# Two-block transformer with parallel mixing branches and mixture of experts

A Trainium2 kernel in Tile, and a series of changes to it. Each change is traced through the code, then its result is given.

The kernel carries 512 tokens of 1024 features as four 128-token tiles in `self.h`, through blocks of parallel mixing branches and a feed-forward part or a mixture of experts. Many matmul operands are split into a high and a low float32r half, and `mm3` adds three of their products in PSUM; ScalarE and VectorE move the sums to SBUF. `merge` interleaves generator chains in the code by cost over weight, and `pipeline` emits, in step s, stage 2 of item s-2, stage 1 of item s-1 and stage 0 of item s. A `Lane` names tags in an SBUF and a PSUM pool, each with a fixed number of buffers. Semaphores follow from the tracked reads and writes, and a new tile of a full tag waits until every access to an older one is done.

## The inputs

The reference program's inputs, by name, type and shape:

~~~text
x: float32 [1, 512, 1024]
positions: int32 [1, 512]
ln_in_g: float32 [1024]
ln_in_b: float32 [1024]
w_in: float32 [2, 1024, 2496]
w_sc_conv: float32 [2, 3, 256]
w_gla_a_up: float32 [2, 2, 16, 128]
b_gla_a: float32 [2, 2, 128]
g_gla_head: float32 [2, 256]
g_mla_q: float32 [2, 256]
w_mla_uq: float32 [2, 256, 384]
g_mla_kv: float32 [2, 128]
w_mla_ukv: float32 [2, 128, 512]
w_cfm_dw: float32 [2, 31, 256]
g_cfm_ln: float32 [2, 256]
b_cfm_ln: float32 [2, 256]
g_branch: float32 [2, 1024]
w_out: float32 [2, 1024, 1024]
ln1_g: float32 [2, 1024]
ln1_b: float32 [2, 1024]
w_ffn_up: float32 [2, 1024, 5632]
w_ffn_dw: float32 [2, 3, 5632]
w_ffn_down: float32 [2, 2816, 1024]
ln2_g: float32 [2, 1024]
ln2_b: float32 [2, 1024]
mem_2: float32 [1, 256, 1024]
positions_2: int32 [1, 512]
w_in_2: float32 [2, 1024, 6216]
b_in_2: float32 [2, 6216]
pool_w_2: float32 [2, 4, 128, 128]
pool_scale_2: float32 [2, 512]
w_mem_kv_2: float32 [2, 1024, 1024]
w_br_2: float32 [2, 3, 512, 1024]
w_out_2: float32 [2, 1024, 1024]
ln1_g_2: float32 [2, 1024]
ln1_b_2: float32 [2, 1024]
w_router_2: float32 [1024, 16]
router_bias_2: float32 [16]
w1_2: float32 [2, 16, 1024, 512]
w3_2: float32 [2, 16, 1024, 512]
w2_2: float32 [2, 16, 512, 1024]
ln2_g_2: float32 [2, 1024]
ln2_b_2: float32 [2, 1024]
~~~

## The kernel

This version passes the check below. Parts that the changes do not touch are left out, as marked.

~~~python
import itertools
import math
from contextlib import ExitStack, contextmanager
import numpy as np
import concourse.bass as bass
import concourse.tile as tile
from concourse import mybir
from concourse.bass import ds
F32 = mybir.dt.float32
FR = mybir.dt.float32r
I32 = mybir.dt.int32
U8 = mybir.dt.uint8
AF = mybir.ActivationFunctionType
OP = mybir.AluOpType
AX = mybir.AxisListType
PSUM = bass.MemoryType.PSUM
DRAM = bass.MemoryType.DRAM
S = 512
D = 1024
NT = 4
EPS = 1e-5
ALPHA = math.sqrt(2.0)
FF = 2816
FT = 22
FFN_PARTS = (6, 4, 4, 4, 4)
NE = 16
NEG = -1.0e30
WIDE = 4
EXTRA = 8
# ... lines 30 to 36 left out
def tok_units(w, c, kp):
    blk = w[kp * 256:(kp + 1) * 256, c * 512:(c + 1) * 512]
    return blk.reshape(2, 128, 512).transpose(1, 0, 2).reshape(128, 1024)
def stack(units):
    return np.stack(units)
def cols(v):
    return v.reshape(-1, 128).T
def rng(a, n):
    return list(range(a, a + n))
def layout(i):
    A = {}
# ... lines 48 to 168 left out
def shape_constants():
# ... lines 170 to 183 left out
    r[64:96, 0] = np.tile(inv1, 2)
    r[96:, 0] = np.tile(inv1, 2)
# ... lines 186 to 188 left out
    r[:, 3] = np.tile(inv2, 4)
    r[:, 4] = math.pi / 2
    r[:, 5] = np.tile(np.repeat(np.float32([-1, 1]), 32), 2)
# ... lines 192 to 201 left out
    return c
def merge(*chains):
    live = [[g, float(total), 0.0] for g, total in chains]
    while live:
        for c in sorted(live, key=lambda c: c[2] / c[1]):
            try:
                cost = next(c[0])
            except StopIteration:
                live.remove(c)
                break
            if cost is not None:
                c[2] += cost
                break
def pipeline(n, *stages):
    k = len(stages)
    for step in range(n + k - 1):
        for s in reversed(range(k)):
            if 0 <= step - s < n:
                stages[s](step - s)
        yield 1.0
class Lane:
    def __init__(self, net, name, ps=0, w=0, v=0):
        self.net, self.name, self.np, self.nw, self.nv = net, name, ps, w, v
        self.pp, self.ps = net.pp, net.ps
    def tile(self, shape, dt, tag, bufs):
        net = self.net
        return self.pp.tile(list(shape), dt, tag=self.name + tag, bufs=bufs, name=net.nm(self.name + tag))
    def P(self, shape=(128, 512), bufs=None):
        net = self.net
        return self.ps.tile(list(shape), F32, tag=self.name + "P", bufs=bufs or self.np, name=net.nm(self.name + "P"))
    def w(self, shape=(128, 512), dt=F32):
        return self.tile(shape, dt, "w", self.nw)
    def v(self, shape=(128, 256), dt=F32):
        return self.tile(shape, dt, "v", self.nv)
    def s(self, shape, dt=F32):
        n = int(np.prod(shape[1:]))
        return self.tile(shape, dt, *(("s16", 12) if n <= 16 else ("s64", 4)))
    def d(self):
        return self.tile((128, 128), F32, "d", 2)
class Net:
    def __init__(self, tc, A, out, ctx, dump=None):
        self.tc, self.nc, self.A, self.out, self.ctx = tc, tc.nc, A, out, ctx
        self.dump = (lambda n, a: dump(self, n, a)) if dump else (lambda *a: None)
        P = lambda name, bufs, **k: ctx.enter_context(tc.tile_pool(name=name, bufs=bufs, **k))
# ... lines 246 to 254 left out
        self.ones = self.cst.tile([128, 128], F32, name="ones")
        nc.vector.memset(self.ones, 1.0)
        self.rc = self.const("rconst", 8)
        self.mhalf = self.cst.tile([128, 4], F32, name="mhalf")
        nc.vector.memset(self.mhalf, -0.5)
    @contextmanager
    def part(self, name):
        outer = getattr(self, "pp", None)
        with self.tc.tile_pool(name=name, bufs=1, reuse_waits="tile") as self.pp:
# ... lines 264 to 266 left out
    def phase(self, name):
        with self.part(name), self.tc.tile_pool(name=name + "_ps", bufs=1, space=PSUM, reuse_waits="tile") as self.ps:
            yield
    def const(self, name, w, pool=None):
        t = (pool or self.cst).tile([128, w], F32, name="c_" + name)
        self.nc.sync.dma_start(t, self.A[name])
        return t
    def nm(self, s):
        self.n += 1
        return f"{s}_{self.n}"
    def g8(self, dt=F32, shape=(128, 4, 512)):
        return self.g8p.tile(list(shape), dt, tag="g8", name=self.nm("g"))
    def new_h(self):
        a, b = self.g8(shape=(128, 2, D)), self.g8(shape=(128, 2, D))
        self.h = [a[:, 0], a[:, 1], b[:, 0], b[:, 1]]
    def row(self, L, name, n):
# ... lines 283 to 285 left out
        return t
    def mm3(self, ps, a, b, start, stop):
        mm = self.nc.tensor.matmul
        mm(ps, a[0], b[0], start=start, stop=False)
        mm(ps, a[0], b[1], start=False, stop=False)
        mm(ps, a[1], b[0], start=False, stop=stop)
    def split(self, hi, lo, src):
        self.nc.scalar.copy(hi, src)
        self.nc.vector.tensor_tensor(out=lo, in0=src, in1=hi.bitcast(F32), op=OP.subtract)
# ... lines 295 to 317 left out
    def stream(self, name):
        return Stream(self, self.A[name])
    def ln_rows(self, i):
        gb = self.g8(shape=(128, 2, D))
        src = self.A["ln_rows"]
        self.nc.sync.dma_start(gb, bass.AP(tensor=src.tensor, offset=src.offset + 2 * i * D,
                                           ap=[[0, 128], [1, 2 * D]]))
        return gb
    def new_x(self):
        return [self.g8(FR) for _ in range(2)], [self.g8(FR) for _ in range(2)]
    def ln_norm(self, L, t, gb, spill=None):
        nc = self.nc
        z = self.h[t]
        st = L.s([128, 2, 6])
        for c in range(2):
            nc.vector.bn_stats(st[:, c, :], z[:, c * 512:(c + 1) * 512])
        mv = L.s([128, 2])
        nc.vector.bn_aggr(mv, st)
        r = self.rsqrt(L, mv[:, 1:2], 1)
        nm = L.s([128, 1])
        nc.vector.scalar_tensor_tensor(nm, mv[:, 0:1], -1.0, r, op0=OP.mult, op1=OP.mult)
        for c in range(2):
            cs = slice(c * 512, c * 512 + 512)
            tmp = L.w()
            if c == 1:
                nc.scalar.activation(tmp, z[:, cs], AF.Identity, bias=nm, scale=r)
                nc.vector.tensor_tensor(out=tmp, in0=tmp, in1=gb[:, 0, cs], op=OP.mult)
                nc.gpsimd.tensor_tensor(out=z[:, cs], in0=tmp, in1=gb[:, 1, cs], op=OP.add)
            else:
                nc.vector.scalar_tensor_tensor(tmp, z[:, cs], mv[:, 0:1], gb[:, 0, cs], op0=OP.subtract, op1=OP.mult)
                nc.vector.scalar_tensor_tensor(z[:, cs], tmp, r, gb[:, 1, cs], op0=OP.mult, op1=OP.add)
        if spill is not None:
            nc.scalar.dma_start(out=spill[t * 128:(t + 1) * 128, :], in_=z)
    def to_feat(self, L, t, x):
        nc = self.nc
        z = self.h[t]
        c = slice(t * 128, (t + 1) * 128)
        for half in range(2):
            ps = L.P((128, 4, 128))
            for j in range(4):
                k = half * 4 + j
                nc.tensor.transpose(ps[:, j, :], z[:, k * 128:(k + 1) * 128], self.ident)
            self.split(x[0][half][:, :, c], x[1][half][:, :, c], ps)
# ... lines 361 to 364 left out
    def leave(self, t, x):
        h = list(self.h)
        def turn(L):
            keep, self.h = self.h, h
            self.to_feat(L, t, x)
            self.h = keep
        self.late.append(turn)
    def xk(self, x, k, c=slice(None)):
        return x[0][k // 4][:, k % 4, c], x[1][k // 4][:, k % 4, c]
    def fm(self, L, u, x):
# ... lines 375 to 388 left out
    def tokmaj(self, L, st, x, use):
        us = [st.next() for _ in range(4)]
        for t in range(NT):
# ... lines 392 to 397 left out
            yield 1
    def tokpart(self, L, st, lhs, kt, first):
        for c in range(2):
            ps = [L.P() for _ in range(NT)]
# ... lines 402 to 408 left out
            for t in range(NT):
                self.add_h(t, c, ps[t], first)
    def tokfinal(self, L, st, lhs, kt, first, done, turn=None):
        us = [[st.next() for _ in range(kt // 2)] for _ in range(2)]
        for t in range(NT):
            for c in range(2):
                ps = L.P()
                for k in range(kt):
                    u = us[c][k // 2]
                    self.mm3(ps, lhs(k, t), tuple(a[:, (k % 2) * 512:(k % 2 + 1) * 512] for a in u),
                             k == 0, k == kt - 1)
                self.add_h(t, c, ps, first)
            done(t)
            if turn is not None and t > 1:
                turn(t - 2)
# ... lines 424 to 436 left out
    def feat_rsqrt(self, L, sq, n):
        nc = self.nc
        r = self.feat_r(L, sq, n)
        R = L.P()
# ... lines 441 to 477 left out
    def start(self, plain=False):
        with self.phase("start"):
            L = Lane(self, "L", ps=4, w=6)
# ... lines 481 to 486 left out
            self.hd = self.dram.tile([S, D], F32, name=self.nm("hd"))
# ... lines 488 to 497 left out
    def reload(self):
        self.new_h()
        for t in range(NT):
            self.nc.sync.dma_start(self.h[t], self.hd[t * 128:(t + 1) * 128, :])
    def block1_consts(self):
        nc = self.nc
        with self.phase("c1"):
            L = Lane(self, "L", w=8)
            t = self.g8(F32, (128, 7, 128))
            nc.sync.dma_start(t, self.A["gmask"])
            self.gmask = self.blk.tile([128, 7, 128], U8, name="gmask")
            nc.vector.tensor_copy(self.gmask, t)
            self.trig = self.blk.tile([128, S], F32, name="trig1")
            self.angles(L, "pos", 0, 1, 2, self.trig)
    def mixers(self, l, x):
        with self.phase(f"mix{l}"):
            return self.mixers_(l, x)
    def mixers_(self, l, x):
        nc = self.nc
        ve, ac = nc.vector, nc.scalar
        A = Lane(self, "A", ps=2)
        G = Lane(self, "G", ps=2, w=5, v=11)
        M = Lane(self, "M", ps=2, w=7, v=5)
        C = Lane(self, "C", w=4)
        C.P = A.P
        LN = Lane(self, "N", w=2)
        LN.P = G.P
        V = self.pp.tile([128, 85], F32, tag="vec", bufs=1, name=self.nm("vec"))
# ... lines 526 to 531 left out
        wu = self.pp.tile([32, 256], F32, tag="wu", bufs=1, name=self.nm("wu"))
# ... lines 533 to 573 left out
        def pad():
            return self.pp.tile([128, S + 30], F32, tag="pad", bufs=3, name=self.nm("pad"))
# ... lines 576 to 615 left out
        def convolutions():
            yield from projections()
            y = branch(0)
            rs[0] = self.feat_r(C, [self.square(C, a) for a in ya], 256)
            for c in range(2):
                self.put(y[:, c], y[:, 2 + c], ya[c], g_br[:, c:c + 1])
            yield 1
            u = []
            for c in range(2):
                acc = self.pp.tile([128, S], F32, tag="cacc", bufs=2, name=self.nm("cacc"))
                ve.tensor_scalar(acc, ubs[c][:, 0:S], w_dw[:, 31 * c:31 * c + 1], None, op0=OP.mult)
                for j in range(1, 31):
                    ve.scalar_tensor_tensor(acc, ubs[c][:, j:j + S], w_dw[:, 31 * c + j:31 * c + j + 1], acc,
                                            op0=OP.mult, op1=OP.add)
                    if j % 10 == 0:
                        yield 0.5
                u.append(acc)
            P = C.P()
            for c in range(2):
                nc.tensor.matmul(P, self.ones, u[c], start=c == 0, stop=c == 1)
            sq = []
            for c in range(2):
                ve.scalar_tensor_tensor(u[c], P, -1.0 / 256, u[c], op0=OP.mult, op1=OP.add)
                sq.append(self.square(C, u[c]))
            yield 1
            R = self.feat_rsqrt(C, sq, 256)
            y = branch(3)
            for c in range(2):
                ve.scalar_tensor_tensor(u[c], u[c], g_cl[:, c:c + 1], R, op0=OP.mult, op1=OP.mult)
                ve.tensor_scalar(u[c], u[c], b_cl[:, c:c + 1], None, op0=OP.add)
                th = C.w()
                ac.activation(th, u[c], AF.Tanh, scale=0.5)
                ve.scalar_tensor_tensor(u[c], th, 1.0, u[c], op0=OP.add, op1=OP.mult)
                ve.tensor_scalar(u[c], u[c], 0.5, None, op0=OP.mult)
                self.put(y[:, c], y[:, 2 + c], u[c], g_br[:, 6 + c:7 + c])
            yield 1
            rs[3] = self.feat_r(C, [self.square(C, a) for a in u], 256)
            yield 1
            self.reload()
            for t in range(NT):
                ac.activation(self.h[t], self.h[t], AF.Copy, scale=ALPHA)
            us = [[ost.next() for _ in range(2)] for _ in range(2)]
            for t in range(NT):
                self.out_part(A, us, t, (0, 3), ys, lambda i: rs[i][:, t:t + 1])
                yield 5.2
            ready.add("out")
        def linear():
            ATd, far = yield from self.gla_scores(G, q, k, dec)
            while "values" not in ready:
                yield None
            ss = []
            for t in range(NT):
                yield from self.gla_out(G, t, ATd, far, gv, gm)
                q2, sq = G.v(), G.s([128, 1])
                ac.activation(q2, gm[t], AF.Square, accum_out=sq)
                rs[1, t] = self.rsqrt(G, sq, 1, scale=1.0 / 256)
            y = branch(1)
            for t in range(NT):
                ps = G.P((128, 2, 128))
                for c in range(2):
                    nc.tensor.transpose(ps[:, c], gm[t][:, c * 128:(c + 1) * 128], self.ident)
                ts = slice(t * 128, t * 128 + 128)
                for c in range(2):
                    self.put(y[:, c, ts], y[:, 2 + c, ts], ps[:, c], g_br[:, 2 + c:3 + c])
                yield 0.5
            ready.add("linear")
        def attended(t, O):
            y = ys[2] if t else branch(2)
            ts = slice(t * 128, t * 128 + 128)
            sq = M.v((128, 2, 128))
            ac.activation(sq, O, AF.Square)
            ps = M.P((128, 1))
            for c in range(2):
                nc.tensor.matmul(ps, sq[:, c], self.ones[:, 0:1], start=c == 0, stop=c == 1)
            rs[2, t] = self.rsqrt(M, ps, 1, scale=1.0 / 256)
            for c in range(2):
                self.put(y[:, c, ts], y[:, 2 + c, ts], O[:, c], g_br[:, 4 + c:5 + c])
            ready.add(("attention", t))
        def output():
            while "out" not in ready:
                yield None
            us = [[ost.next() for _ in range(2)] for _ in range(2)]
            gb.append(self.ln_rows(1 + 2 * l))
            for t in range(NT):
                while "linear" not in ready or ("attention", t) not in ready:
                    yield None
                self.out_part(A, us, t, (1, 2), ys, lambda i: rs[i, t])
                self.ln_norm(LN, t, gb[0])
                if t == 0:
                    nx.append(self.new_x())
                else:
                    self.to_feat(LN, t - 1, nx[0])
                yield 5.2
            self.leave(3, nx[0])
        ost = self.stream(f"wout{l}")
        merge((linear(), 56), (self.mla(M, wm, cq, ckv, kr, g_q, g_kv, attended), 44), (convolutions(), 80),
              (output(), 20))
        return nx[0]
    def out_part(self, L, us, t, pair, ys, r):
        for c in range(2):
            z = self.h[t][:, c * 512:(c + 1) * 512]
            for i, b in enumerate(pair):
                ps = L.P()
                for k in range(2):
                    lhs = tuple(ys[b][:, j + k, t * 128:(t + 1) * 128] for j in (0, 2))
                    self.mm3(ps, lhs, tuple(a[:, k * 512:(k + 1) * 512] for a in us[c][i]), k == 0, k == 1)
                self.nc.vector.scalar_tensor_tensor(z, ps, r(b), z, op0=OP.mult, op1=OP.add)
    def put(self, hi, lo, src, g):
        self.nc.scalar.activation(hi, src, AF.Copy, scale=g)
        self.nc.vector.scalar_tensor_tensor(lo, src, g, hi.bitcast(F32), op0=OP.mult, op1=OP.subtract)
    def gla_scores(self, L, q, k, dec):
        nc = self.nc
        ve, ac, po = nc.vector, nc.scalar, nc.gpsimd
        T = 1.0 / 16.0
        fs_bp = self.g8()
        FP, BS, FS, BP = dec[:, 0], dec[:, 1], fs_bp[:, 0], fs_bp[:, 1]
        FP2, BS2 = dec[:, 2], dec[:, 3]
        FS2, BP2 = fs_bp[:, 2], fs_bp[:, 3]
        ATd = self.g8()
        hw = lambda a, m: a.rearrange("p (n h m) -> p n h m", h=2, m=m)
        def diag(Q, K, lv):
            for h in range(4):
                ps = L.P((128, NT, 128))
                r = slice(32 * h, 32 * h + 32)
                for t in range(NT):
                    nc.tensor.matmul(ps[:, t, :], K[r, t * 128:(t + 1) * 128], Q[r, t * 128:(t + 1) * 128],
                                     start=True, stop=True, tile_position=(32 * h, 0))
                dst = ATd[:, h, :].rearrange("p (t x) -> p t x", t=NT)
                if lv is None:
                    ac.copy(dst, ps)
                else:
                    ve.copy_predicated(dst, self.gmask[:, lv:lv + 1, :].to_broadcast([128, NT, 128]), ps)
# ... lines 748 to 751 left out
        while m < S:
            if m < 128:
                Q, K = L.w(), L.w()
            else:
# ... lines 756 to 758 left out
                Q, K = qk[:, 2 * i], qk[:, 2 * i + 1]
# ... lines 760 to 768 left out
            else:
                K = k
# ... lines 771 to 800 left out
    def gla_out(self, L, t, ATd, far, gv, gm):
# ... lines 802 to 806 left out
        for h in range(4):
            r = slice(32 * h, 32 * h + 32)
            ps = L.P((128, 384))
            for i, s in enumerate(ss_t):
                _, Q, K = far[min(i, 1)]
# ... lines 812 to 841 left out
    def mla(self, L, wm, cq, ckv, kr, g_q, g_kv, attended):
        nc = self.nc
        ve, ac = nc.vector, nc.scalar
        R = self.feat_rsqrt(L, [self.square(L, a) for a in cq], 256)
# ... lines 846 to 848 left out
        R = self.feat_rsqrt(L, [self.square(L, ckv)], 128)
        ve.scalar_tensor_tensor(ckv, ckv, g_kv, R, op0=OP.mult, op1=OP.mult)
        yield 1
        Q, K = self.g8(), self.g8()
        T = self.trig
        v = []
        for t in range(NT):
            ps = L.P((128, 256))
            nc.tensor.matmul(ps, ckv[:, t * 128:(t + 1) * 128], wm[:, 1, 256:512], start=True, stop=True)
            vt = L.v()
            ac.copy(vt, ps)
            v.append(vt)
        yield 1
        def queries(h):
            ps = L.P()
            for k in range(2):
                o = (2 * h + k) * 128
                nc.tensor.matmul(ps, wm[:, 0, o:o + 128], cq[k], start=k == 0, stop=k == 1)
            ac.copy(Q[0:64, h], ps[0:64])
            tmp = L.w()
            ve.tensor_tensor(out=Q[64:96, h], in0=ps[64:96], in1=T[64:96], op=OP.mult)
            ve.tensor_tensor(out=tmp[64:96], in0=ps[96:128], in1=T[96:128], op=OP.mult)
            ve.tensor_tensor(out=Q[64:96, h], in0=Q[64:96, h], in1=tmp[64:96], op=OP.add)
        def keys(h):
            ps = L.P()
            nc.tensor.matmul(ps, wm[:, 1, h * 64:h * 64 + 128], ckv, start=True, stop=True)
            for j in range(2):
                ac.copy(K[0:64, h + j], ps[64 * j:64 * j + 64])
                nc.gpsimd.tensor_copy(K[64:96, h + j], kr[64:96])
        for h in (0, 2):
            keys(h)
# ... lines 880 to 883 left out
        PP, PT, O = {}, {}, {}
        def scores(i):
            t, h = divmod(i, 4)
            ps = L.P()
            nc.tensor.matmul(ps, Q[0:96, h, t * 128:(t + 1) * 128], K[0:96, h], start=True, stop=True)
            PP[i] = L.w()
            mx = L.s([128, 1])
            ve.reduce_max(out=mx, in_=ps, axis=AX.X)
            r = self.softmax(L, ps, mx, 96 ** -0.5, PP[i])
            ve.tensor_scalar(PP[i], PP[i], r, None, op0=OP.mult)
        def turn(i):
            pt = self.ps.tile([128, 4, 128], F32, tag="T", bufs=1, name=self.nm("T"))
            for j in range(4):
                nc.tensor.transpose(pt[:, j, :], PP[i][:, j * 128:(j + 1) * 128], self.ident)
            PT[i] = L.w((128, 4, 128))
            ac.copy(PT[i], pt)
        def attend(i):
            t, h = divmod(i, 4)
            if h == 0:
                O[t] = self.ps.tile([128, 2, 128], F32, tag="O", bufs=1, name=self.nm("O"))
            if h % 2 == 0:
                return
            for j in range(4):
                for b in range(2):
                    c = (h - 1 + b) * 64
                    nc.tensor.matmul(O[t][64 * b:64 * b + 64, h // 2], v[j][:, c:c + 64], PT[i - 1 + b][:, j, :],
                                     start=j == 0, stop=j == 3, tile_position=(0, 64 * b))
            if h == 3:
                attended(t, O[t])
        for _ in pipeline(16, scores, turn, attend):
            yield 2.2
    def ffn(self, l, x):
        with self.phase(f"ffn{l}"):
            return self.ffn_(l, x)
    def ffn_(self, l, x):
        nc = self.nc
        ve, ac = nc.vector, nc.scalar
        A = Lane(self, "A", ps=4, w=8)
        B = Lane(self, "B", ps=4, w=3)
        V = self.pp.tile([128, 132], F32, tag="vec", bufs=1, name=self.nm("vec"))
# ... lines 924 to 927 left out
        for part, n in enumerate(FFN_PARTS):
            hid = []
            for m in range(m0, m0 + n):
# ... lines 931 to 951 left out
                self.split(hid[-1][0], hid[-1][1], th)
            lhs = lambda k, t: tuple(a[:, t * 128:(t + 1) * 128] for a in hid[k])
            if part < len(FFN_PARTS) - 1:
                self.tokpart(B, dn, lhs, n, part == 0)
            else:
                gb = self.ln_rows(2 + 2 * l)
                nx = self.new_x()
                self.hd = self.dram.tile([S, D], F32, name=self.nm("hd"))
# ... lines 960 to 965 left out
    def block2_consts(self):
        nc = self.nc
        with self.phase("c2"):
            L = Lane(self, "L", w=8)
# ... lines 970 to 972 left out
            self.tri, self.one_r = (self.blk.tile([128, 128], FR, name=n) for n in ("tri_r", "one_r"))
# ... lines 974 to 979 left out
            self.wr = [self.blk.tile([128, 8, 16], FR, name=f"wr{i}") for i in range(2)]
            self.split(self.wr[0], self.wr[1], wr.rearrange("p (k e) -> p k e", k=8))
            self.rb = self.blk.tile([128, 16], F32, name="rb")
            src = self.A["rbias"]
            nc.sync.dma_start(self.rb, bass.AP(tensor=src.tensor, offset=src.offset, ap=[[0, 128], [1, 16]]))
            self.rank = self.blk.tile([128, 2, 4], F32, name="rank")
            for j in range(2):
                nc.vector.tensor_scalar(self.rank[:, j], self.iota[:, 0:4], float(j - 3), None, op0=OP.add)
            self.ahead = [self.blk.tile([128, 16, 4 + i], F32, name=f"ahead{i}") for i in (1, 2, 3)]
            for a in self.ahead:
                nc.vector.memset(a, 0.0)
            self.dp1 = self.blk.tile([128, 8], F32, name="dp1")
            for j in range(8):
                nc.vector.tensor_scalar(self.dp1[:, j:j + 1], self.rc[:, 6:7], float(128 * j + 1), None, op0=OP.add)
            self.cos2 = self.blk.tile([128, S], F32, name="cos2")
            self.sin2 = self.blk.tile([128, S], F32, name="sin2")
            self.angles(L, "pos2", 3, 4, None, self.cos2)
            self.angles(L, "pos2", 3, None, 5, self.sin2)
            self.xd = self.dram.tile([S, D], F32, name="xd")
            self.yd = self.dram.tile([2 * S, D], F32, name="yd")
# ... lines 1000 to 1012 left out
    def mixing_(self, l, x):
        nc = self.nc
        ve, ac = nc.vector, nc.scalar
        A = Lane(self, "A", ps=2)
        B = Lane(self, "B", ps=1, w=6)
        I = Lane(self, "I", ps=3, w=4)
        I.Ps = I.P
        V = self.pp.tile([128, 49], F32, tag="vec", bufs=1, name=self.nm("vec"))
        nc.sync.dma_start(V, self.A[f"xvec{l}"])
        bias = lambda i: V[:, i:i + 1]
        hb = self.pp.tile([128, 24], F32, tag="hb", bufs=1, name=self.nm("hb"))
        ve.tensor_scalar(hb, V[:, 21:45], 0.5, None, op0=OP.mult)
        kept = lambda tag, n=512: self.pp.tile([128, n], F32, tag=tag, bufs=1, name=self.nm(tag))
# ... lines 1026 to 1043 left out
        iw = self.pp.tile([128, NT, 8], F32, tag="iw", bufs=1, name=self.nm("iw"))
# ... lines 1045 to 1066 left out
        with self.part(f"xmem{l}"):
            H = Lane(self, "H", w=4, v=6)
            H.P = I.P
            merge((self.index(I, iq, ik2, iw, mb), 8), (projections(), 12),
                  (self.memory(H, kv, queries, bm), 18))
        acc = [self.g8(), self.g8()]
        bst, gst = self.stream(f"wbr{l}"), self.stream(f"xgate{l}")
        bd = [self.pp.tile([128, NT, S], FR, tag="bd%d" % i, bufs=1, name=self.nm("bd")) for i in range(2)]
        qk = {}
        def heads():
            for j in range(4):
                q, k = (self.pp.tile([128, S], F32, tag=n, bufs=2, name=self.nm(n)) for n in "qk")
# ... lines 1079 to 1083 left out
        def gates(n, br, out=None):
            for m in range(8):
# ... lines 1086 to 1092 left out
                for k in range(4):
                    self.mm3(ps, tuple(a[:, o + k * 128:o + (k + 1) * 128] for a in u),
                             (br[0][:, k], br[1][:, k]), k == 0, k == 3)
                a = acc[m // 4][:, m % 4]
                if n == 0:
                    ve.scalar_tensor_tensor(a, th, 1.0, ps, op0=OP.add, op1=OP.mult)
                else:
# ... lines 1100 to 1102 left out
                    else:
                        ve.tensor_tensor(out=th, in0=a, in1=th, op=OP.add)
                        hi, lo = self.xk(out, m)
                        ac.activation(hi, th, AF.Copy, scale=0.5)
                        ve.scalar_tensor_tensor(lo, th, 0.5, hi.bitcast(F32), op0=OP.mult, op1=OP.subtract)
                yield 1
        def early():
            yield from gates(0, bm)
            yield from gates(1, bp)
        with self.part(f"xatt{l}"):
            merge((heads(), 7), (self.attention(I, qk, v, mb, bd), 34), (early(), 16))
        m = self.new_x()
        merge((gates(2, bd, m), 1))
        return m
    def merged(self, l, m, logits):
        nc = self.nc
        A = Lane(self, "A", ps=3)
        N = Lane(self, "N", ps=3, w=4)
        R = Lane(self, "R", ps=2)
        self.reload()
        ost = self.stream(f"xwout{l}")
        gb = self.ln_rows(5 + 2 * l)
        lhs = lambda k0: (lambda k, t: self.xk(m, k0 + k, slice(t * 128, t * 128 + 128)))
        self.tokfinal(A, ost, lhs(0), 4, True, lambda t: None)
        x = self.new_x()
        low = R.P((NE, S))
        lg = R.P((128, NT, NE))
        def router(t):
            c = slice(t * 128, t * 128 + 128)
            for k in range(8):
                self.mm3(low[:, c], (self.wr[0][:, k], self.wr[1][:, k]), self.xk(x, k, c), k == 0, k == 7)
            sb = N.tile((NE, 128), F32, "low", 2)
            nc.scalar.copy(sb, low[:, c])
            nc.tensor.transpose(lg[:, t], sb, self.ident[0:NE, 0:NE])
        self.tokfinal(A, ost, lhs(4), 4, False, lambda t: self.ln_norm(N, t, gb, self.xd),
                      lambda t: self.to_feat(N, t, x))
        self.to_feat(N, 2, x)
        for t in range(3):
            router(t)
        self.to_feat(N, 3, x)
        router(3)
        nc.scalar.activation(logits, lg, AF.Tanh, scale=0.5)
    def index(self, L, iq, ik2, iw, mb):
        nc = self.nc
        ve, ac = nc.vector, nc.scalar
        ve.memset(mb[0], 0.0)
        ve.memset(mb[0][0:64, 64:128], NEG)
        for t in range(1, NT):
            n = 128 * (t + 1)
            sc = mb[t]
            for h in range(8):
                r = slice(64 * (h % 2), 64 * (h % 2) + 64)
                ps = L.P((128, n))
                nc.tensor.matmul(ps, iq[r, h // 2, t * 128:(t + 1) * 128], ik2[r, :n], start=True, stop=True)
                rel = L.w()
                ac.activation(rel[:, :n], ps, AF.Relu, scale=0.125)
                if h == 0:
                    ve.tensor_scalar(sc, rel[:, :n], iw[:, t, 0:1], None, op0=OP.mult)
                else:
                    ve.scalar_tensor_tensor(sc, rel[:, :n], iw[:, t, h:h + 1], sc, op0=OP.mult, op1=OP.add)
                if h % 4 == 3:
                    yield 1
            ve.memset(sc[0:64, n - 64:n], -2e38)
            for i in range(16):
                m8 = L.s([128, 8])
                ve.max(m8, sc)
                ve.match_replace(sc, m8, sc, -3e38)
                if i % 8 == 7:
                    yield 1
            ve.tensor_scalar(sc, sc, -3e38, NEG, op0=OP.not_equal, op1=OP.mult)
    def memory_kv(self, L, l, mem):
# ... lines 1174 to 1178 left out
        for h in range(4):
            u = ms.next()
            ps = L.P((128, 256))
            for k in range(8):
                self.mm3(ps, tuple(a[:, k * 128:(k + 1) * 128] for a in u),
                         (mem[0][:, k], mem[1][:, k]), k == 0, k == 7)
            ac.copy(mk[:, h], ps)
        vp = [L.P() for _ in range(2)]
        for kp in range(4):
            u = ms.next()
            for j in range(2):
                k = 2 * kp + j
                for t in range(2):
                    c = slice(t * 128, t * 128 + 128)
                    self.mm3(vp[t], (mem[0][:, k, c], mem[1][:, k, c]),
                             tuple(a[:, j * 512:(j + 1) * 512] for a in u), k == 0, k == 7)
# ... lines 1195 to 1197 left out
    def memory(self, L, kv, queries, br):
# ... lines 1199 to 1201 left out
        PP, PT, O = {}, {}, {}
        def scores(i):
            h, t = divmod(i, NT)
            ps = L.P((128, 256))
            nc.tensor.matmul(ps, queries[h][:, t * 128:(t + 1) * 128], mk[:, h], start=True, stop=True)
            PP[i] = L.v()
            mx = L.s([128, 1])
            ve.reduce_max(out=mx, in_=ps, axis=AX.X)
            r = self.softmax(L, ps, mx, 128 ** -0.5, PP[i])
            ac.activation(PP[i], PP[i], AF.Copy, scale=r)
        def turn(i):
            pt = self.ps.tile([128, 2, 128], F32, tag="T", bufs=1, name=self.nm("T"))
            for j in range(2):
                nc.tensor.transpose(pt[:, j, :], PP[i][:, j * 128:(j + 1) * 128], self.ident)
            PT[i] = L.v((128, 2, 128))
            ac.copy(PT[i], pt)
        def attend(i):
            h, t = divmod(i, NT)
            if t == 0:
                O[h] = self.ps.tile([128, S], F32, tag="O", bufs=1, name=self.nm("O"))
            for j in range(2):
                nc.tensor.matmul(O[h][:, t * 128:(t + 1) * 128], kv[:, 2 + j, h * 128:(h + 1) * 128], PT[i][:, j, :],
                                 start=j == 0, stop=j == 1)
            if t == NT - 1:
                self.split(br[0][:, h], br[1][:, h], O[h])
        while 0 not in queries:
            yield None
        for i, _ in enumerate(pipeline(16, scores, turn, attend)):
            yield 1
            while i + 1 < 16 and (i + 1) // NT not in queries:
                yield None
    def pool(self, L, g, ps, bias, V, pw, br):
# ... lines 1234 to 1250 left out
        ps = L.P()
        nc.tensor.matmul(ps, pw[:, g * 128:(g + 1) * 128], d, start=True, stop=True)
        sc = V[:, 45 + g:46 + g]
        ac.activation(br[0][:, g], ps, AF.Copy, scale=sc)
        ve.scalar_tensor_tensor(br[1][:, g], ps, sc, br[0][:, g].bitcast(F32), op0=OP.mult, op1=OP.subtract)
    def attention(self, L, qk, v, mb, br):
        nc = self.nc
        ve, ac = nc.vector, nc.scalar
        PP, PT, O = {}, {}, {}
        def scores(i):
            j, t, hh = i // 8, i // 2 % 4, i % 2
            q, k = qk[j]
            r = slice(64 * hh, 64 * hh + 64)
            n = 128 * (t + 1)
            ps = L.P((128, n))
            nc.tensor.matmul(ps, q[r, t * 128:n], k[r, :n], start=True, stop=True)
            sm = L.w()[:, :n]
            mx = L.s([128, 1])
            ve.tensor_tensor_reduce(sm, ps, mb[t], op0=OP.add, op1=OP.max, scale=1.0, scalar=-3e38, accum_out=mx)
            rr = self.softmax(L, sm, mx, 0.125, sm)
            ve.tensor_scalar(sm, sm, rr, None, op0=OP.mult)
            PP[i] = sm
        def turn(i):
            t = i // 2 % 4
            pt = self.ps.tile([128, t + 1, 128], F32, tag="T", bufs=1, name=self.nm("T"))
            for s in range(t + 1):
                nc.tensor.transpose(pt[:, s, :], PP[i][:, s * 128:(s + 1) * 128], self.ident)
            PT[i] = self.pp.tile([128, 4, 128], F32, tag="PT", bufs=3, name=self.nm("PT"))
            ac.copy(PT[i][:, :t + 1], pt)
        def attend(i):
            j, t, hh = i // 8, i // 2 % 4, i % 2
            if i % 8 == 0:
                O[j] = self.ps.tile([128, S], F32, tag="O", bufs=1, name=self.nm("O"))
            if hh == 0:
                return
            for s in range(t + 1):
                for b in range(2):
                    c = (2 * j + b) * 64
                    nc.tensor.matmul(O[j][64 * b:64 * b + 64, t * 128:(t + 1) * 128], v[:, s, c:c + 64],
                                     PT[i - 1 + b][:, s, :], start=s == 0, stop=s == t, tile_position=(0, 64 * b))
            if i % 8 == 7:
                self.split(br[0][:, j], br[1][:, j], O[j])
        while 0 not in qk:
            yield None
        for i, _ in enumerate(pipeline(32, scores, turn, attend)):
            yield 1
            while i + 1 < 32 and (i + 1) // 8 not in qk:
                yield None
    def route(self, L, l, th):
        nc = self.nc
        ve = nc.vector
        tt = lambda o, a, b, op: ve.tensor_tensor(out=o, in0=a, in1=b, op=op)
        stt = ve.scalar_tensor_tensor
        kt = lambda shape: self.pp.tile([128] + shape, F32, tag="keep%d" % len(shape), bufs=5, name=self.nm("keep"))
        rt = lambda shape: L.tile([128] + shape, F32, "rt", 9)
# ... lines 1306 to 1311 left out
        m1, m2, m3 = (L.s([128, 16]) for _ in range(3))
        flat = lambda a: a.rearrange("p x a -> p (x a)")
        tt(flat(hi), pair[:, :, 0], pair[:, :, 1], OP.max)
        tt(flat(lo), pair[:, :, 0], pair[:, :, 1], OP.min)
        D = self.ahead
# ... lines 1317 to 1336 left out
        stt(e2, e1, 100.0, i4.to_broadcast([128, NT, 4]), op0=OP.mult, op1=OP.add)
        rank = lambda k: self.rank[:, k:k + 1, :].to_broadcast([128, 16, 4])
        top = [rt([NT * 4, 4]) for _ in range(3)]
        tt(top[0], diff[0], rank(1), OP.is_le)
# ... lines 1341 to 1347 left out
        both = L.tile([128, 5, 16], FR, "both", 1)
        ve.tensor_scalar(both[:, 4], self.iota[:, 0:16], 0.0, None, op0=OP.mult)
        grp = lambda a: a.rearrange("p t (g e) -> p (t g) e", e=4)
        tt(grp(both[:, 0:4]), top[0], ogb, OP.mult)
        E = [kt([NT, 16]) for _ in range(2)]
        for j in range(2):
            tt(grp(E[j]), top[1 + j], ogb, OP.mult)
        rk = L.P((128, 5, 16))
        mm = nc.tensor.matmul
        mm(rk, self.tri, both, start=True, stop=False)
        for t in range(NT):
            mm(rk[:, t + 1:5], self.one_r, both[:, t:t + 1].to_broadcast([128, 4 - t, 16]), start=False, stop=t == NT - 1)
        t = [rt([NT, 16]) for _ in range(2)]
        sc = [L.s([128, NT]) for _ in range(2)]
# ... lines 1362 to 1367 left out
        X = [L.tile([128, NT, 32], F32, "X", 2) for _ in range(2)]
        wide = lambda a: a.unsqueeze(2).to_broadcast([128, NT, 16])
        for j in range(2):
            tt(X[j][:, :, 0:16], E[j], wide(self.dp1[:, 4 * j:4 * j + 4]), OP.mult)
        r = [kt([NT]) for _ in range(2)]
        t = [rt([NT, 16]) for _ in range(2)]
        for j in range(2):
            tt(t[j], E[j], rk[:, 0:4], OP.mult)
        cnt = L.s([128, 16])
        ve.tensor_copy(cnt, rk[:, 4, :])
        ve.reciprocal(wsum, wsum)
        for j in range(2):
            ve.reduce_sum(out=r[j], in_=t[j], axis=AX.X)
        g = [kt([NT]) for _ in range(2)]
        for j in range(2):
            tt(g[j], sc[j], wsum, OP.mult)
        for j in range(2):
            tt(X[j][:, :, 16:32], E[j], wide(g[j]), OP.mult)
        T = L.P((128, 32))
        for j in range(2):
            for t in range(NT):
                oh = L.d()
                ve.tensor_scalar(oh, self.iota, r[j][:, t:t + 1], None, op0=OP.is_equal)
                mm(T, oh, X[j][:, t], start=(j, t) == (0, 0), stop=(j, t) == (1, NT - 1))
        idx = self.slots(L, T, 16)
        t16 = lambda name: self.pp.tile([128, 16], F32, name=f"{name}{l}")
        nx, xs, xe, one = t16("nx"), t16("xs"), t16("xe"), t16("one")
        ve.tensor_scalar(nx, cnt, 128.5, None, op0=OP.is_gt)
        for c in (256.5, 384.5):
            stt(nx, cnt, c, nx, op0=OP.is_gt, op1=OP.add)
        ve.memset(one, 1.0)
        ve.tensor_tensor_scan(xe, one, nx, 0.0, op0=OP.mult, op1=OP.add)
        tt(xs, xe, nx, OP.subtract)
        ctr = self.pp.tile([128, 1], F32, name=f"ctr{l}")
        ve.memset(ctr, 0.0)
        n = self.pp.tile([128, 1], I32, name=f"nblk{l}")
        ve.tensor_copy(n, xe[:, 15:16])
        return idx, (E, g, r, xs, xe, ctr, n)
    def slots(self, L, T, n):
        ve = self.nc.vector
        out = self.pp.tile([128, 3, n], I32, name=self.nm("slots"), tag="slot%d" % n, bufs=1)
        none, second, d = (L.s([128, n]) for _ in range(3))
        ve.tensor_scalar(none, T[:, 0:n], 0.0, 65536.0, op0=OP.is_equal, op1=OP.mult)
        ve.tensor_scalar(second, T[:, 0:n], 512.5, -512.0, op0=OP.is_gt, op1=OP.mult)
        ve.scalar_tensor_tensor(d, T[:, 0:n], -1.0, none, op0=OP.add, op1=OP.add)
        ve.tensor_tensor(out=out[:, 1], in0=d, in1=second, op=OP.add)
        ve.tensor_copy(out[:, 0], d)
        ve.tensor_copy(out[:, 2].bitcast(F32), T[:, n:2 * n])
        return out
    def gather(self, xg, idx, e):
        self.nc.gpsimd.indirect_dma_start(out=xg, out_offset=None, in_=self.xd,
                                          in_offset=bass.IndirectOffsetOnAxis(ap=idx[:, 1, e:e + 1], axis=0),
                                          bounds_check=S - 1, oob_is_err=False)
    def turn(self, L, xg):
        xt = L.tile((128, 2, 8, 128), FR, "xt", 1)
        for half in range(2):
            ps = L.P((128, 4, 128))
            for j in range(4):
                k = half * 4 + j
                self.nc.tensor.transpose(ps[:, j, :], xg[:, k * 128:(k + 1) * 128], self.ident)
            self.split(xt[:, 0, half * 4:half * 4 + 4], xt[:, 1, half * 4:half * 4 + 4], ps)
        return xt
    def up(self, L, st, xt):
# ... lines 1431 to 1433 left out
        for i in range(2):
            for kp in range(4):
                u = st.next()
                for j in range(2):
                    k = 2 * kp + j
                    self.mm3(ph[i], (xt[:, 0, k], xt[:, 1, k]), tuple(a[:, j * 512:(j + 1) * 512] for a in u),
                             k == 0, k == 7)
        a = L.tile((128, 512), F32, "a", 2)
# ... lines 1442 to 1445 left out
    def down(self, L, st, a, idx, e):
# ... lines 1447 to 1451 left out
        hi, lo = L.tile((128, 4, 128), FR, "hi", 1), L.tile((128, 4, 128), FR, "lo", 1)
        ac.activation(hi, ps, AF.Copy, scale=0.5)
        ve.scalar_tensor_tensor(lo, ps, 0.5, hi.bitcast(F32), op0=OP.mult, op1=OP.subtract)
        y = L.tile((128, D), F32, "y", 1)
# ... lines 1456 to 1466 left out
    def moe(self, l, lg, last):
        nc = self.nc
        ve, ac = nc.vector, nc.scalar
        L = Lane(self, "L", ps=1)
        T, H, Y = Lane(self, "T", ps=2), Lane(self, "H", ps=2, w=3), Lane(self, "Y", ps=3)
        idx, info = self.route(L, l, lg)
        turns = itertools.count()
        def wide():
            if next(turns) in range(WIDE, WIDE + EXTRA):
                return self.g8(shape=(128, 2, D)), nc.sync
            return self.wide.tile([128, 2, D], F32, tag="wide", bufs=WIDE, name=self.nm("wide")), nc.sync
# ... lines 1478 to 1495 left out
        self.hd = self.dram.tile([S, D], F32, name=self.nm("hd"))
        x = None if last else self.new_x()
        for t in range(NT):
            yy = self.wide.tile([128, 2, D], F32, tag="wide", bufs=WIDE, name=self.nm("yy"))
# ... lines 1500 to 1508 left out
    def overflow(self, L, lanes, l, xg, info):
# ... lines 1510 to 1513 left out
        with self.tc.For_i(0, rv, 1):
# ... lines 1515 to 1526 left out
            T = L.P((128, 2))
            for j in range(2):
                m = L.tile([128, NT, 16], F32, "rt", 9)
# ... lines 1530 to 1533 left out
                for t in range(NT):
                    X = L.s([128, 2])
# ... lines 1536 to 1563 left out
    def run2(self, x, upto):
        with self.part("block2"):
            self.blk = self.pp
            self.block2_consts()
            for l in range(2):
                m = self.mixing(l, x)
                with self.part(f"wide{l}"):
                    self.wide = self.pp
                    lg = self.pp.tile([128, NT, NE], F32, tag="lg", bufs=1, name=self.nm("lg"))
                    with self.phase(f"xout{l}"):
                        self.merged(l, m, lg)
                    if upto == 101 + 10 * l:
                        return self.finish()
                    with self.phase(f"moe{l}"):
                        x = self.moe(l, lg, l == 1)
                    if upto == 102 + 10 * l:
                        return self.finish()
# ... lines 1581 to 1584 left out
class Stream:
    def __init__(self, net, src, base=None, wide=None):
        self.net, self.src, self.base, self.wide, self.i = net, src, base, wide, 0
    def load(self, n):
        net, i = self.net, self.i
        queue = net.nc.sync
        if n == 1:
            raw = net.rawp.tile([128, 1, 1024], F32, tag="raw", name=net.nm("raw"))
# ... lines 1593 to 1597 left out
    def next(self):
# ... lines 1599 to 1604 left out
        hi = net.ringp.tile([128, 1024], FR, tag="hi", name=net.nm("hi"))
        lo = net.ringp.tile([128, 1024], FR, tag="lo", name=net.nm("lo"))
        net.split(hi, lo, raw)
        return hi, lo
def body(tc, A, out, upto=99, dump=None):
    with ExitStack() as ctx:
        Net(tc, A, out, ctx, dump).run(upto)
def kernel(**inputs):
    import concourse.bacc as bacc
    from concourse.bass_utils import run_bass_kernel_spmd
    nc = bacc.Bacc("TRN2", target_bir_lowering=False, num_devices=1)
    arrays = layout(inputs)
    A = {n: nc.dram_tensor("in_" + n, a.shape, mybir.dt.from_np(a.dtype), kind="ExternalInput").ap()
         for n, a in arrays.items()}
    out = nc.dram_tensor("out_0", (S, D), F32, kind="ExternalOutput").ap()
    with tile.TileContext(nc, schedule_with_timeline_sim=True) as tc:
        body(tc, A, out)
    r = run_bass_kernel_spmd(nc, [{"in_" + n: a for n, a in arrays.items()}], core_ids=[0])
    return r.results[0]["out_0"].reshape(1, S, D)
~~~

## The check

Each version is built for the chip and then run in the instruction-level simulator with its race detector on. The run must end, and the outputs must be finite and agree with the reference within bounds. A version can fail by a data race (a PSUM bank conflict among them), a semaphore race, a deadlock, NaN or inf, wrong values, a read of memory that it has not written, or a refusal by the build. The simulator fills memory that was never written with NaN and refuses most reads of bytes that still belong to an earlier tile. Tile gives a tile its slot at its first write; tiles of one tag take their slots in the order in which the code first writes them, while other ready work may be reordered; a deadlock over slots is found when the kernel is built.

## Change 1, to the kernel above

~~~diff
--- before.py
+++ after.py
@@ -901,13 +901,10 @@
             t, h = divmod(i, 4)
             if h == 0:
                 O[t] = self.ps.tile([128, 2, 128], F32, tag="O", bufs=1, name=self.nm("O"))
-            if h % 2 == 0:
-                return
+            o = O[t][64 * (h % 2):64 * (h % 2) + 64, h // 2]
             for j in range(4):
-                for b in range(2):
-                    c = (h - 1 + b) * 64
-                    nc.tensor.matmul(O[t][64 * b:64 * b + 64, h // 2], v[j][:, c:c + 64], PT[i - 1 + b][:, j, :],
-                                     start=j == 0, stop=j == 3, tile_position=(0, 64 * b))
+                nc.tensor.matmul(o, v[j][:, h * 64:(h + 1) * 64], PT[i][:, j, :], start=j == 0, stop=j == 3,
+                                 tile_position=(0, 64 * (h % 2)))
             if h == 3:
                 attended(t, O[t])
         for _ in pipeline(16, scores, turn, attend):
~~~

In `mla`, `attend` now issues one head's matmuls on every call, reading only `PT[i]`, instead of two heads' matmuls on every odd `h`. Two things are to be checked: whether each `start=True` matmul into a slice of `O[t]` leaves the other heads' finished sums intact, and whether the columns of `v[j]`, the tile `PT[i]` and the partitions of `o` all belong to head `h`.

`O[t]` is `[128, 2, 128]` in F32, 1024 bytes per partition, so all four heads lie in one PSUM bank. Heads 0 and 1 take partitions 0–63 and 64–127 of half 0, heads 2 and 3 the same partitions of half 1. Each call issues one whole group, `start=j == 0` to `stop=j == 3`. The Trainium skill, page "PSUM — Partial Sum Buffer", states that a starting matmul clears written-bits, not data, in its bank over the 32-partition quadrants it writes. Head 2's start finds head 0's sum complete: its bits go, its data stays, and nothing adds there again. Head 1 uses other quadrants.

`scores` and `attend` both use `t, h = divmod(i, 4)`, and `turn(i)` fills all four blocks of `PT[i]` one step before `attend(i)`. The kernel above paired `PT[i - 1 + b]` with columns `(h - 1 + b) * 64`, that is each head with its own number times 64, which `h * 64` repeats. `tile_position=(0, 64 * (h % 2))` equals the start partition of `o`. `attended` runs at `h == 3`, after all four groups.

Verdict: it passes the check.

Result: the version passed the check.

## Change 2, on top of change 1

~~~diff
--- before.py
+++ after.py
@@ -1255,7 +1255,7 @@
         ve, ac = nc.vector, nc.scalar
         PP, PT, O = {}, {}, {}
         def scores(i):
-            j, t, hh = i // 8, i // 2 % 4, i % 2
+            j, hh, t = i // 8, i // 4 % 2, i % 4
             q, k = qk[j]
             r = slice(64 * hh, 64 * hh + 64)
             n = 128 * (t + 1)
@@ -1268,23 +1268,20 @@
             ve.tensor_scalar(sm, sm, rr, None, op0=OP.mult)
             PP[i] = sm
         def turn(i):
-            t = i // 2 % 4
+            t = i % 4
             pt = self.ps.tile([128, t + 1, 128], F32, tag="T", bufs=1, name=self.nm("T"))
             for s in range(t + 1):
                 nc.tensor.transpose(pt[:, s, :], PP[i][:, s * 128:(s + 1) * 128], self.ident)
-            PT[i] = self.pp.tile([128, 4, 128], F32, tag="PT", bufs=3, name=self.nm("PT"))
+            PT[i] = self.pp.tile([128, 4, 128], F32, tag="PT", bufs=2, name=self.nm("PT"))
             ac.copy(PT[i][:, :t + 1], pt)
         def attend(i):
-            j, t, hh = i // 8, i // 2 % 4, i % 2
+            j, hh, t = i // 8, i // 4 % 2, i % 4
+            h = 2 * j + hh
             if i % 8 == 0:
                 O[j] = self.ps.tile([128, S], F32, tag="O", bufs=1, name=self.nm("O"))
-            if hh == 0:
-                return
             for s in range(t + 1):
-                for b in range(2):
-                    c = (2 * j + b) * 64
-                    nc.tensor.matmul(O[j][64 * b:64 * b + 64, t * 128:(t + 1) * 128], v[:, s, c:c + 64],
-                                     PT[i - 1 + b][:, s, :], start=s == 0, stop=s == t, tile_position=(0, 64 * b))
+                nc.tensor.matmul(O[j][64 * hh:64 * hh + 64, t * 128:(t + 1) * 128], v[:, s, h * 64:(h + 1) * 64],
+                                 PT[i][:, s, :], start=s == 0, stop=s == t, tile_position=(0, 64 * hh))
             if i % 8 == 7:
                 self.split(br[0][:, j], br[1][:, j], O[j])
         while 0 not in qk:
@@ -1614,7 +1611,7 @@
     A = {n: nc.dram_tensor("in_" + n, a.shape, mybir.dt.from_np(a.dtype), kind="ExternalInput").ap()
          for n, a in arrays.items()}
     out = nc.dram_tensor("out_0", (S, D), F32, kind="ExternalOutput").ap()
-    with tile.TileContext(nc, schedule_with_timeline_sim=True) as tc:
+    with tile.TileContext(nc) as tc:
         body(tc, A, out)
     r = run_bass_kernel_spmd(nc, [{"in_" + n: a for n, a in arrays.items()}], core_ids=[0])
     return r.results[0]["out_0"].reshape(1, S, D)
~~~

In `attention`, steps now run head by head with one head per `attend`, `PT` drops to two buffers, and `TileContext` loses `schedule_with_timeline_sim=True`. Two things are to be checked: whether two `PT` slots cover every tile still to be read when `turn` writes the next, and whether `scores`, `turn` and `attend` derive the same head and `t` from `i`.

`pipeline` walks `reversed(range(k))`, so step s emits `attend(s-2)`, `turn(s-1)`, `scores(s)`. `attend(i)` now reads `PT[i]` alone. When `turn(s-1)` first writes `PT[s-1]`, the two slots belong to `PT[s-2]` and `PT[s-3]`, and the matmuls that read them stand earlier in the code. Neither release depends on anything after the new write, so `bufs=2` is enough. The dropped flag concerns scheduling; first writes of tag `PT` keep their code order and every dependency stays.

`scores` and `attend` use `j, hh, t = i // 8, i // 4 % 2, i % 4`, and `turn` uses `t = i % 4`. For i = 13 all have t = 1: `scores` takes partitions 64–127 of `qk[1]`, `turn` writes blocks 0 and 1, and `attend` reads blocks 0 and 1 against columns 192:256 of `v`, head 3. `O[j]` fills one bank of 2048 bytes. Each start clears only bits in its head's quadrants, where the earlier t columns are already finished. `i % 8 == 7` is hh = 1, t = 3, so `split` follows the eighth group.

Verdict: it passes the check.

Result: the version passed the check.

## Change 3, to the kernel above

~~~diff
--- before.py
+++ after.py
@@ -1275,19 +1275,16 @@
             pt = self.ps.tile([128, t + 1, 128], F32, tag="T", bufs=1, name=self.nm("T"))
             for s in range(t + 1):
                 nc.tensor.transpose(pt[:, s, :], PP[i][:, s * 128:(s + 1) * 128], self.ident)
-            PT[i] = self.pp.tile([128, 4, 128], F32, tag="PT", bufs=3, name=self.nm("PT"))
+            PT[i] = self.pp.tile([128, 4, 128], F32, tag="PT", bufs=2, name=self.nm("PT"))
             ac.copy(PT[i][:, :t + 1], pt)
         def attend(i):
-            j, t, hh = i // 8, i // 2 % 4, i % 2
+            j, hh, t = i // 8, i // 4 % 2, i % 4
+            h = 2 * j + hh
             if i % 8 == 0:
                 O[j] = self.ps.tile([128, S], F32, tag="O", bufs=1, name=self.nm("O"))
-            if hh == 0:
-                return
             for s in range(t + 1):
-                for b in range(2):
-                    c = (2 * j + b) * 64
-                    nc.tensor.matmul(O[j][64 * b:64 * b + 64, t * 128:(t + 1) * 128], v[:, s, c:c + 64],
-                                     PT[i - 1 + b][:, s, :], start=s == 0, stop=s == t, tile_position=(0, 64 * b))
+                nc.tensor.matmul(O[j][64 * hh:64 * hh + 64, t * 128:(t + 1) * 128], v[:, s, h * 64:(h + 1) * 64],
+                                 PT[i][:, s, :], start=s == 0, stop=s == t, tile_position=(0, 64 * hh))
             if i % 8 == 7:
                 self.split(br[0][:, j], br[1][:, j], O[j])
         while 0 not in qk:
~~~

In `attention`, `attend` now handles one head per call with `j, hh, t = i // 8, i // 4 % 2, i % 4`, and `PT` drops from three buffers to two. Two things are to be checked: whether two `PT` slots suffice for the order of `turn` and `attend`, and whether the blocks of `PT[i]` that `attend` reads are those that `scores` and `turn` produced for that head and `t`.

`pipeline` emits `attend(s-2)` before `turn(s-1)` in every step, and `attend(i)` reads only `PT[i]`. The readers of both older `PT` tiles therefore precede the write of the next, and two slots suffice.

`scores` still decodes `j, t, hh = i // 8, i // 2 % 4, i % 2`, and `turn` still has `t = i // 2 % 4`. For i = 0 every stage gets zeros and agrees. For i = 1, `turn` gets t = 0: it transposes one block and `ac.copy(PT[i][:, :t + 1], pt)` fills block 0 of `PT[1]`. `attend(1)` decodes hh = 0, t = 1 and loops s over 0 and 1, so its second matmul reads `PT[1][:, 1, :]`, bytes 512–1023 of the row. No instruction wrote that block. `PT[1]` is the second tile on two slots, so no earlier `PT` tile filled it either; the bytes are left from an earlier tile, and the read is refused.

A chip would add a product of those stale bytes into `O[0]`. The heads are also confused, since `PT[1]` holds head 1 and is multiplied by head 0's values, but only the final comparison would show that.

Verdict: it reads memory that it has not written, or goes out of bounds.

Result: the version read memory that it had not written, or went out of bounds.

~~~text
RuntimeError: Attempt to read data for sbuf tensor PT_2394_12536 (id: 1761) accessed memory that's potentially conflicting with
  - Hv_2277_12056 (line 228, 
~~~

## Change 4, on top of change 2

~~~diff
--- before.py
+++ after.py
@@ -708,7 +708,7 @@
                 yield 5.2
             self.leave(3, nx[0])
         ost = self.stream(f"wout{l}")
-        merge((linear(), 56), (self.mla(M, wm, cq, ckv, kr, g_q, g_kv, attended), 44), (convolutions(), 80),
+        merge((linear(), 52), (self.mla(M, wm, cq, ckv, kr, g_q, g_kv, attended), 48), (convolutions(), 105),
               (output(), 20))
         return nx[0]
     def out_part(self, L, us, t, pair, ys, r):
@@ -1113,31 +1113,24 @@
         return m
     def merged(self, l, m, logits):
         nc = self.nc
-        A = Lane(self, "A", ps=3)
-        N = Lane(self, "N", ps=3, w=4)
-        R = Lane(self, "R", ps=2)
+        A = Lane(self, "A", ps=2)
+        N = Lane(self, "N", ps=2, w=4)
+        R = Lane(self, "R", ps=1)
         self.reload()
         ost = self.stream(f"xwout{l}")
         gb = self.ln_rows(5 + 2 * l)
         lhs = lambda k0: (lambda k, t: self.xk(m, k0 + k, slice(t * 128, t * 128 + 128)))
         self.tokfinal(A, ost, lhs(0), 4, True, lambda t: None)
         x = self.new_x()
-        low = R.P((NE, S))
         lg = R.P((128, NT, NE))
-        def router(t):
-            c = slice(t * 128, t * 128 + 128)
+        def turn(t):
+            self.to_feat(N, t, x)
             for k in range(8):
-                self.mm3(low[:, c], (self.wr[0][:, k], self.wr[1][:, k]), self.xk(x, k, c), k == 0, k == 7)
-            sb = N.tile((NE, 128), F32, "low", 2)
-            nc.scalar.copy(sb, low[:, c])
-            nc.tensor.transpose(lg[:, t], sb, self.ident[0:NE, 0:NE])
-        self.tokfinal(A, ost, lhs(4), 4, False, lambda t: self.ln_norm(N, t, gb, self.xd),
-                      lambda t: self.to_feat(N, t, x))
-        self.to_feat(N, 2, x)
-        for t in range(3):
-            router(t)
-        self.to_feat(N, 3, x)
-        router(3)
+                self.mm3(lg[:, t, :], self.xk(x, k, slice(t * 128, t * 128 + 128)),
+                         (self.wr[0][:, k], self.wr[1][:, k]), k == 0, k == 7)
+        self.tokfinal(A, ost, lhs(4), 4, False, lambda t: self.ln_norm(N, t, gb, self.xd), turn)
+        for t in (2, 3):
+            turn(t)
         nc.scalar.activation(logits, lg, AF.Tanh, scale=0.5)
     def index(self, L, iq, ik2, iw, mb):
         nc = self.nc
@@ -1367,8 +1360,6 @@
         t = [rt([NT, 16]) for _ in range(2)]
         for j in range(2):
             tt(t[j], E[j], rk[:, 0:4], OP.mult)
-        cnt = L.s([128, 16])
-        ve.tensor_copy(cnt, rk[:, 4, :])
         ve.reciprocal(wsum, wsum)
         for j in range(2):
             ve.reduce_sum(out=r[j], in_=t[j], axis=AX.X)
@@ -1384,6 +1375,8 @@
                 ve.tensor_scalar(oh, self.iota, r[j][:, t:t + 1], None, op0=OP.is_equal)
                 mm(T, oh, X[j][:, t], start=(j, t) == (0, 0), stop=(j, t) == (1, NT - 1))
         idx = self.slots(L, T, 16)
+        cnt = L.s([128, 16])
+        ve.tensor_copy(cnt, rk[:, 4, :])
         t16 = lambda name: self.pp.tile([128, 16], F32, name=f"{name}{l}")
         nx, xs, xe, one = t16("nx"), t16("xs"), t16("xe"), t16("one")
         ve.tensor_scalar(nx, cnt, 128.5, None, op0=OP.is_gt)
~~~

The `merge` weights change, `merged` computes router logits directly into `lg` with fewer PSUM buffers, and `route` copies `cnt` after `slots`. Two things are to be checked: whether the four accumulation groups sharing the bank of `lg` keep one another's sums, and whether `T` can take its slot in lane `L`, given `ps=1` and the position of the last read of `rk`.

`lg` is `[128, NT, NE]` in F32, 256 bytes per partition in one bank. `turn(t)` issues 8 `mm3` calls, 24 matmuls, with one start, and the four groups follow one another in code order on the same bank. By the Trainium skill, page "PSUM — Partial Sum Buffer", a start clears bits and leaves data, so each finished group survives the next start.

`rk` and `T` are both `L.P` tiles, and `L = Lane(self, "L", ps=1)` gives that tag one slot. The last reader of `rk` is now `ve.tensor_copy(cnt, rk[:, 4, :])`, placed after `self.slots(L, T, 16)`. The first `mm(T, oh, ...)` must wait for that copy. The copy cannot move forward: `cnt` is an `L.s([128, 16])` tile of tag `s16`, the tag of `none`, `second` and `d` in `slots`, which the code writes first. `none` reads `T[:, 0:n]`.

So `T` waits for the slot of `rk`, `rk` for the `cnt` copy, the copy for the first write of `none`, and `none` for `T`. Two `oh` tiles fill tag `d`, the third waits behind them, and the build finds the deadlock.

Verdict: it deadlocks.

Result: the version deadlocked.

~~~text
DeadlockException: Deadlock detected!
Tile raw_3786_18437 (needed by I-18438, InstDMACopy from kernel.py::1583) is waiting for a slot of tag 'raw' of pool 'raw' (bufs=3); all of that tag's slots are held by raw_3774_18341, raw_3778_18373, raw_3782_18405.
Tile hi_2998_15222 (needed by I-15224, InstTensorCopy from kernel.py::293) is waiting for a slot of tag 'hi' of pool 'ring' (bufs=4); all of that tag's slots are held by hi_2988_15178, hi_2990_15188, hi_2993_15200, hi_2995_15210.
Tile LP_2967_15100 (needed by I-15103, InstMatmult from kernel.py::1376) is waiting for a slot of tag 'LP' of pool 'moe0_ps' (bufs=1); all of that tag's slots are held by LP_2953_15065.
[cut]
~~~

## Change 5, on top of change 1

~~~diff
--- before.py
+++ after.py
@@ -708,7 +708,7 @@
                 yield 5.2
             self.leave(3, nx[0])
         ost = self.stream(f"wout{l}")
-        merge((linear(), 56), (self.mla(M, wm, cq, ckv, kr, g_q, g_kv, attended), 44), (convolutions(), 80),
+        merge((linear(), 52), (self.mla(M, wm, cq, ckv, kr, g_q, g_kv, attended), 48), (convolutions(), 105),
               (output(), 20))
         return nx[0]
     def out_part(self, L, us, t, pair, ys, r):
@@ -1255,7 +1255,7 @@
         ve, ac = nc.vector, nc.scalar
         PP, PT, O = {}, {}, {}
         def scores(i):
-            j, t, hh = i // 8, i // 2 % 4, i % 2
+            j, hh, t = i // 8, i // 4 % 2, i % 4
             q, k = qk[j]
             r = slice(64 * hh, 64 * hh + 64)
             n = 128 * (t + 1)
@@ -1268,7 +1268,7 @@
             ve.tensor_scalar(sm, sm, rr, None, op0=OP.mult)
             PP[i] = sm
         def turn(i):
-            t = i // 2 % 4
+            t = i % 4
             pt = self.ps.tile([128, t + 1, 128], F32, tag="T", bufs=1, name=self.nm("T"))
             for s in range(t + 1):
                 nc.tensor.transpose(pt[:, s, :], PP[i][:, s * 128:(s + 1) * 128], self.ident)
@@ -1614,7 +1614,7 @@
     A = {n: nc.dram_tensor("in_" + n, a.shape, mybir.dt.from_np(a.dtype), kind="ExternalInput").ap()
          for n, a in arrays.items()}
     out = nc.dram_tensor("out_0", (S, D), F32, kind="ExternalOutput").ap()
-    with tile.TileContext(nc, schedule_with_timeline_sim=True) as tc:
+    with tile.TileContext(nc) as tc:
         body(tc, A, out)
     r = run_bass_kernel_spmd(nc, [{"in_" + n: a for n, a in arrays.items()}], core_ids=[0])
     return r.results[0]["out_0"].reshape(1, S, D)
~~~

The `merge` weights in `mixers_` change, `scores` and `turn` in `attention` take a new decoding of `i`, and `schedule_with_timeline_sim=True` goes. Two things are to be checked: whether the chains under the new weights still first-write tiles of shared tags in an order that frees their slots, and whether `attend` reads blocks of `PT[i - 1 + b]` that `turn` wrote for its head and `t`.

`merge` uses the weights only in `c[2] / c[1]`, to choose which chain emits next. In the lines shown, where two chains share a lane's PSUM tag, flags hand it over: `C.P = A.P` serves `convolutions`, and `output` waits for `"out" in ready`; `LN.P = G.P` serves `output` only after `"linear"` is set. The weights cannot swap those first writes.

`turn` now has `t = i % 4` and copies blocks 0 to t of `PT[i]`. `attend` still has `j, t, hh = i // 8, i // 2 % 4, i % 2` and, on odd i, reads blocks 0 to its own t of `PT[i - 1]` and `PT[i]`. At i = 1 it needs block 0 of both; at i = 3 blocks 0 and 1 of tiles with three and four blocks written. At i = 5 its t is 2, while `turn(4)` had t = 0 and wrote one block. With s = 1, b = 0 the matmul reads `PT[4][:, 1, :]`, which was never written. `PT[4]` is the fifth tile on three slots, so those bytes belong to an earlier `PT` tile and the read is refused.

A chip would add a product of the stale block. From i = 1 heads and positions are already confused, but only the output comparison would catch that.

Verdict: it reads memory that it has not written, or goes out of bounds.

Result: the version read memory that it had not written, or went out of bounds.

~~~text
RuntimeError: Attempt to read data for sbuf tensor PT_2418_12595 (id: 1779) accessed memory that's potentially conflicting with
  - PT_2394_12536 (line 1275, 
~~~

## Change 6, on top of change 2

~~~diff
--- before.py
+++ after.py
@@ -708,7 +708,7 @@
                 yield 5.2
             self.leave(3, nx[0])
         ost = self.stream(f"wout{l}")
-        merge((linear(), 56), (self.mla(M, wm, cq, ckv, kr, g_q, g_kv, attended), 44), (convolutions(), 80),
+        merge((linear(), 52), (self.mla(M, wm, cq, ckv, kr, g_q, g_kv, attended), 48), (convolutions(), 105),
               (output(), 20))
         return nx[0]
     def out_part(self, L, us, t, pair, ys, r):
@@ -1113,9 +1113,9 @@
         return m
     def merged(self, l, m, logits):
         nc = self.nc
-        A = Lane(self, "A", ps=3)
-        N = Lane(self, "N", ps=3, w=4)
-        R = Lane(self, "R", ps=2)
+        A = Lane(self, "A", ps=2)
+        N = Lane(self, "N", ps=2, w=4)
+        R = Lane(self, "R", ps=1)
         self.reload()
         ost = self.stream(f"xwout{l}")
         gb = self.ln_rows(5 + 2 * l)
@@ -1384,6 +1384,8 @@
                 ve.tensor_scalar(oh, self.iota, r[j][:, t:t + 1], None, op0=OP.is_equal)
                 mm(T, oh, X[j][:, t], start=(j, t) == (0, 0), stop=(j, t) == (1, NT - 1))
         idx = self.slots(L, T, 16)
+        cnt = L.s([128, 16])
+        ve.tensor_copy(cnt, rk[:, 4, :])
         t16 = lambda name: self.pp.tile([128, 16], F32, name=f"{name}{l}")
         nx, xs, xe, one = t16("nx"), t16("xs"), t16("xe"), t16("one")
         ve.tensor_scalar(nx, cnt, 128.5, None, op0=OP.is_gt)
~~~

The `merge` weights change, lanes `A`, `N` and `R` in `merged` each get one PSUM buffer fewer, and `route` gains a second `cnt` copy from `rk` after `slots`. Two things are to be checked: whether `low` and `lg` can both be served by the buffers of lane `R`, and whether `T` can take its slot in lane `L` given the last read of `rk`.

`low` and `lg` are both `R.P` tiles, and `R = Lane(self, "R", ps=1)` gives their tag one slot. `router(0)` writes `low` first, copies `low[:, c]` into `sb`, and transposes `sb` into `lg[:, t]`, the first write of `lg`. That write needs the slot of `low`, which is free only after the last copy out of `low`, in `router(3)`.

Each `sb` is `N.tile((NE, 128), F32, "low", 2)`, so two exist at once. Those of `router(0)` and `router(1)` take both slots; the third, in `router(2)`, waits for the first to be released by its transpose into `lg`. That closes the circle: `lg` waits for `low`, `low` for the copy in `router(3)`, that copy for `sb` slots, and the first `sb` for its transpose into `lg`.

In `route`, `rk` and `T` share the one slot of lane `L`. The second `cnt` copy reads `rk` after `slots`, and by tag `s16` it comes after `none`, which reads `T`; `T` waits for `rk`. This is a second circle, but `route` receives the logits that `merged` makes from `lg`, so the circle in `merged` stops the build first.

Verdict: it deadlocks.

Result: the version deadlocked.

~~~text
DeadlockException: Deadlock detected!
Tile raw_3792_18452 (needed by I-18453, InstDMACopy from kernel.py::1592) is waiting for a slot of tag 'raw' of pool 'raw' (bufs=3); all of that tag's slots are held by raw_3780_18356, raw_3784_18388, raw_3788_18420.
Tile hi_3004_15237 (needed by I-15239, InstTensorCopy from kernel.py::293) is waiting for a slot of tag 'hi' of pool 'ring' (bufs=4); all of that tag's slots are held by hi_2994_15193, hi_2996_15203, hi_2999_15215, hi_3001_15225.
Tile RP_2875_14641 (needed by I-14922, InstMatmult from kernel.py::1133) is waiting for a slot of tag 'RP' of pool 'xout0_ps' (bufs=1); all of that tag's slots are held by RP_2874_14640.
[cut]
~~~
